# A change to a kernel

A Trainium2 kernel in raw Bass. Each change is traced through the code before it is run; then its result is given, and at the end why.

## The inputs

From the reference program:

~~~python
D_MODEL = 1024
BATCH = 1
SEQ = 256
DEPTH = 2
CTX_LEN = 256
GRID_W = 64
N_EVEN = (DEPTH + 1) // 2
N_ODD = DEPTH // 2
DEEPNORM_ALPHA = (2.0 * DEPTH) ** 0.25
DEEPNORM_BETA = (8.0 * DEPTH) ** -0.25
LN_EPS = 1e-5
RMS_EPS = 1e-6
N_MOD = 9
D_FF = 2816
MACARON_WEIGHT = 0.5
GDN_HEADS = 4
GDN_HEAD_DIM = 128
GDN_WIDTH = GDN_HEADS * GDN_HEAD_DIM
GDN_CONV = 5
GDN_CHUNK = 64
CONV_CH = D_MODEL // 2
CONV_WIDTH = 31
EVEN_SPLITS = (3 * GDN_WIDTH, 4 * GDN_WIDTH, 4 * GDN_WIDTH + 4 * GDN_HEADS)
EVEN_IN = 4 * GDN_WIDTH + 4 * GDN_HEADS + 2 * CONV_CH
EVEN_OUT = GDN_WIDTH + CONV_CH
ATT_HEADS = 8
ATT_KV_HEADS = 2
ATT_GROUP = ATT_HEADS // ATT_KV_HEADS
ATT_HEAD_DIM = 128
ATT_BLOCK = 128
ROPE_THETA = 10000.0
ODD_IN = (ATT_HEADS + 2 * ATT_KV_HEADS) * ATT_HEAD_DIM
ODD_OUT = ATT_HEADS * ATT_HEAD_DIM
HEAD_DIM = 64
A_HEADS = 8
B_HEADS = 8
M_HEADS = 4
M_HEAD_DIM = 128
BRANCH_WIDTH = 512
N_BRANCH = 3
MOBA_BLOCK = 256
MOBA_TOPK = 3
IDX_HEADS = 8
IDX_DIM = 64
def setup_inputs(seed=0):
    out = dict(first_inputs(seed))
    for name, value in second_inputs(seed + 1).items():
        if name != "x":
            out[name + "_2"] = value
    return out
def setup_inputs(seed=0):
    import zlib
    import numpy as np
    out = dict(_drawn_inputs(seed))
    spreads = {}
    factors = {'ctx': 4.92,
     'ada_b': 4.662,
     'gdn_a_log': 4.968,
     'gdn_dt_bias': 3.319,
     'gdn_out_norm': 8.0,
     'cf_dw_bias': 8.0,
     'cf_ln_g': 8.0,
     'cf_ln_b': 8.0,
     'attn_q_norm': 8.0,
     'attn_k_norm': 8.0,
     'norm_g_2': 4.277,
     'mem_norm_g_2': 8.0,
     'final_g_2': 2.722}
    for name, (base, spread) in spreads.items():
        noise = np.random.default_rng([zlib.crc32(name.encode()), seed]).standard_normal(out[name].shape)
        drawn = base * np.exp(spread * noise) if base else spread * noise
        out[name] = __import__('jax').numpy.asarray(drawn.astype(out[name].dtype))
    for name, factor in factors.items():
        out[name] = (out[name] * factor).astype(out[name].dtype)
    return out
~~~

## The kernel

This version passes the check below. Parts that the changes do not touch are left out, as marked.

~~~python
from contextlib import ExitStack
import numpy as np
import concourse.bass as bass
from concourse import mybir
F32 = mybir.dt.float32
F32R = mybir.dt.float32r
ALU = mybir.AluOpType
ACTF = mybir.ActivationFunctionType
AXX = mybir.AxisListType.X
MUL, ADD, SUB = ALU.mult, ALU.add, ALU.subtract
D, T, L = 1024, 512, 256
KD = D // 128
# ... lines 13 to 27 left out
def param_list():
# ... lines 29 to 39 left out
    for l in range(2):
# ... lines 41 to 45 left out
        add(f"mnorm2_{l}", 8, lambda a, l=l: cols(a["mem_norm_g_2"][l]))
# ... lines 47 to 102 left out
    C, S, R = np.ones((128, L)), np.zeros((128, L)), np.zeros((128, 128))
# ... lines 104 to 140 left out
    def sig(self, *key, by=None, also=None, n=1):
        name = by or SEMAPHORE.get(key[0], key[0])
        self.total[name] = self.total.get(name, 0) + n
        for k in (key, also):
            if k:
                self.at[k] = (name, self.total[name])
        return self.sems.get(name), n
    def done(self, *key):
        name, value = self.at[key] if self.sems else (None, 0)
        return self.sems.get(name), value
# ... lines 151 to 159 left out
    def wait_ge(self, sem, value):
        if sem is not None and self.seen.get(sem.name, 0) < value:
            self.seen[sem.name] = value
            self.eng.wait_ge(sem, value)
    def all(self, steps, done):
        for key in steps:
            self.wait_ge(*done(*key))
class Rot:
    def __init__(self, bufs):
        self.bufs, self.free, self.i = bufs, [[] for _ in bufs], -1
# ... lines 170 to 172 left out
        free, self.free[self.i] = self.free[self.i], None
        return self.bufs[self.i], free, self.i
    def give(self, i, *steps):
        self.free[i] = list(steps)
def halves(n):
    return [(0, 0, 256), (1, 256, 512)] if n == T else [(0, 0, n)]
def build(nc, nch, W, PRM, CST, XT, MT, OUT, stage="all"):
    ctx = ExitStack()
    with ctx:
# ... lines 182 to 185 left out
        X = sb("X", KD * T)
# ... lines 187 to 197 left out
        arow = sb("arow", 1024)
# ... lines 199 to 205 left out
        def P(name, a=0, b=None):
            t, o, w = at[name]
            return t[:, o + a:o + (w if b is None else b)]
# ... lines 209 to 221 left out
        MX = [X[:, k * T + 256:(k + 1) * T] for k in range(KD)]
        XM = [(R(k * T, T), R((KD + k) * T, T)) for k in range(KD)]
        wk = [work[:, 512 * i:512 * i + 512] for i in range(9)]
        accS, accQ, w_mean, w_rstd = wk[5:9]
# ... lines 226 to 236 left out
        R1, R2 = accS, B(20720, 512)
# ... lines 238 to 240 left out
        S = [B(18672 + d * 512, 512) for d in range(2)]
# ... lines 242 to 244 left out
        lane = [[(B(LN0 + d * 1024, 256), B(LN0 + d * 1024 + 256, 512), accQ[:, 0:256] if d else B(LN0 + 768, 256)) for d in range(2)],
                [(w_[:, 0:256], arow[:, 512 * d:512 * d + 512], w_[:, 256:512]) for d, w_ in enumerate((w_mean, w_rstd))]]
# ... lines 247 to 262 left out
        sig, done = signals.sig, signals.done
        tiles, side, ends, kinds, split_halves, split_at = [], [], set(), [], [], {}
        CUT = ("cut",)
        def order():
# ... lines 267 to 272 left out
            arows = Rot([arow[:, 0:512], arow[:, 512:1024]])
            gens, later, trickle, fillers, lower = [], [], [], [], []
            def new():
                pos["n"] += 1
                return pos["n"]
# ... lines 278 to 371 left out
            def by_token(key, name, idx, c0, w, xs, src, out, need, between=None):
# ... lines 373 to 378 left out
                for i in range(len(xs)):
                    yield "evacuate", key + (i,), out[i], both[i][0][:, 0:w], [key] + need
                    banks.give(both[i][2], ("evac",) + key + (i,))
                return [("evac",) + key + (i,) for i in range(len(xs))]
            def dual(raw, hi, lo, need, eng="pool"):
                u = new()
                yield "dual", u, raw, hi, lo, need, eng
                if eng == "pool":
                    pos["pool_before"] = ("dlo", u)
                return "dlo", u
            def spread(n, col, need):
                b, free, bi = banks.get()
                u = new()
                yield "spread", u, b, col, n, need + free
                return b, ("spread", u), bi
            def columns(n, squares):
                b, free, bi = banks.get()
                col, cfree, ci = cols_.get()
                u = new()
                yield "colsum", u, b, squares, n, free
                return u, b, bi, col, cfree, ci
            def root(n, c, scale, eps):
                u, b, bi, col, cfree, ci = c
                nb = n // 128
                yield "root", u, col[:, 0:nb], sums_in(b, nb), scale, eps, [("colsum", u)] + cfree
# ... lines 404 to 410 left out
            class Sums:
# ... lines 412 to 415 left out
                def acc(self, eng, dst, src, copy, need):
                    u = new()
# ... lines 418 to 421 left out
                def add(self, ap, need, last=False):
                    sq, free, i = sqs.get()
                    sq = sq[:, 0:self.n]
                    u = new()
# ... lines 426 to 432 left out
                    if not self.both and self.count % 2 == 0:
                        self.p = yield from self.acc("dve", accS, sq, self.count == 2, [("sq", u)] + self.p)
                        sqs.give(i, *self.p)
                        return
                    if self.both:
                        self.s = yield from self.acc(eng, accS, ap, first, need + self.s)
                    self.q = yield from self.acc(eng, accQ, sq, first, [("sq", u)] + self.q)
                    sqs.give(i, *self.q)
                def mean(self, count, eps):
                    n, nb = self.n, self.n // 128
                    bs, sfree, si = banks.get()
                    us = new()
                    yield "colsum", us, bs, [(accS, self.s)] + self.last, n, sfree
                    c = yield from columns(n, [(accQ, self.q)] + self.last_sq)
                    sqs.give(self.sq_at, ("colsum", c[0]))
                    u, b, bi, col, cfree, ci = c
                    pos["colsum"] = ("colsum", u)
# ... lines 450 to 455 left out
                def finish(self, count, eps, fills=(0, 0, 0), between=None):
                    n, nb = self.n, self.n // 128
                    if not self.both:
                        yield from fill(fills[0])
                        c = yield from columns(n, [(accQ, self.q), (accS, self.p)] + self.last_sq)
                        sqs.give(self.sq_at, ("colsum", c[0]))
                        pos["colsum"] = ("colsum", c[0])
# ... lines 463 to 480 left out
            def first_groups(ms, parts):
                G, Bc = (sm(16).rearrange("p (m s) -> p m s", s=2) for _ in range(2))
                def turn(e, row, ri):
# ... lines 484 to 486 left out
                    arows.give(ri, ("ada_t", 0, e))
# ... lines 488 to 493 left out
                def parted(k):
                    m, mi = split.pop(k)
                    t = yield from dual(m, *XM[k], [("first_mod", k)], "dve")
# ... lines 497 to 503 left out
                row, rfree, ri = arows.get()
                for e in range(2):
                    if e:
                        before, row, rfree, ri = (row, ri), *arows.get()
# ... lines 508 to 523 left out
                parts += [one_by_one(k, turn(1, row, ri) if k == 3 else ()) for k in range(2, KD)]
# ... lines 525 to 591 left out
            def norm_cols(g, b, l, i_shift, i_scale):
                G, Bc = (sm(16).rearrange("p (m s) -> p m s", s=2) for _ in range(2))
                u = new()
# ... lines 595 to 597 left out
            def gate_cols(l, i, half):
                gt = sm(16).rearrange("p (m s) -> p m s", s=2)
                u = new()
# ... lines 601 to 603 left out
            def residual(key, bank, bi, k, n, gate, sums, xneed):
                u = new()
                yield "residual", u, k, n, bank, gate[0], [key, gate[1]], xneed
                banks.give(bi, ("res_x", u))
                def squares():
                    return sums.add(Xt[k][:, 0:n], [("res_x", u)], k == KD - 1)
# ... lines 610 to 613 left out
            class Norm:
                def __init__(self, n, keep, g, b, nxt):
                    self.n, self.keep, self.g, self.b, self.nxt, self.u = n, keep, g, b, nxt, new()
# ... lines 617 to 620 left out
                def chain(self, sums):
                    self.need = sums.q
                    self.mean, self.r = yield from sums.finish(D, "eps5")
                def tile(self, k):
# ... lines 625 to 634 left out
                    t = yield from dual(m[:, 0:n], XM[k][0][:, 0:n], XM[k][1][:, 0:n], self.read[k])
# ... lines 636 to 649 left out
            def next_norm(n, keep, sums, g, b, nxt):
                norm = Norm(n, keep, g, b, nxt)
                yield from norm.chain(sums)
                return norm.xs, norm
            class Squares:
                def __init__(self, n, eps):
                    self.n, self.u = n, new()
# ... lines 657 to 661 left out
                def finish(self, count, eps, fills=(0, 0, 0), between=None):
                    c = "whole", self.b, self.bi, self.col, self.cfree, self.ci
                    pos["colsum"] = ("colsum", "whole")
# ... lines 665 to 671 left out
            def layer_norm(n, sums, g, b):
                pos["pool"] = True
                c, mean = yield from sums.mean(D, "eps5")
                u, col = c[0], c[3]
                yield "ln_sub", u, 0, n, mean[0], [mean[1]] + sums.q
# ... lines 677 to 679 left out
                for k in range(1, KD):
                    yield "ln_sub", u, k, n, mean[0], [mean[1]] + sums.q
# ... lines 682 to 699 left out
            def ffn(f, n, xs, ms, ln, nxt, early=(), late=(), free=(), parts=()):
# ... lines 701 to 720 left out
                for m in range(KF):
# ... lines 722 to 734 left out
                    h = yield from dual(t[:, 0:n], H[m][0], H[m][1], [("glu", f, m)])
# ... lines 736 to 749 left out
                sums = Sums(n, need=[pos["colsum"]] if "colsum" in pos else [])
                srcm = []
                for k in range(KD):
                    if f == 3 and k < 4:
                        yield from scaled_later(1, MN1, [("mem_v", 0)], (2 * k, 2 * k + 1), srcm)
                    b, bi = yield from linear(("down", f, k), tile_of("ffn_w_down", (l, j), 128 * k), [(H[m][0], H[m][1], [hs[m]]) for m in range(KF)], n)
                    yield from residual(("down", f, k), b, bi, k, n, gate, sums, xs[k])
                pos["auto"] = None
                yield from drain()
                if not nxt:
                    fillers.append(keys_between(1, srcm, [("attn_out", KD - 1)]))
                    return (yield from layer_norm(n, sums, *ln))
                nxt = yield from norm_cols(*nxt)
                return (yield from next_norm(n, T if f < 2 else L, sums, *ln, nxt))
# ... lines 764 to 775 left out
            def conformer_norm(freed, srcs, spread_banks):
                sums = Sums(T, need=freed + [("qe", 3, 1)])
                for m in range(4):
                    yield from sums.add(CF[m], [("conformer", 30, m)], m == 3)
                    yield CUT
                bs, sfree, si = banks.get()
                us = new()
                yield "colsum", us, bs, [(accS, sums.s)] + sums.last, T, sfree
                u, b, bi, col, cfree, ci = yield from columns(T, [(accQ, sums.q)] + sums.last_sq)
                sqs.give(sums.sq_at, ("colsum", u))
                pos["cf_sums"] = ("colsum", u)
# ... lines 787 to 796 left out
                r, rkey, ri = yield from spread(T, col[:, 8:12], [("inv", "cf")])
                cols_.give(ci, rkey)
                yield CUT
                def norm(m):
                    yield "conformer_norm", m, mean, mkey, r, rkey
                def silu(m):
                    w, free, i = tmps.get()
                    yield "conformer_silu", m, w, free
                    t = yield from dual(w, CM[m][0], CM[m][1], [("cf_silu", m), ("qe", 3, 1)])
# ... lines 806 to 814 left out
                spread_banks[:] = [mi, ri]
                yield "sqrt_table",
            def l2norm(m):
                sq, free, i = sqs.get()
                u = new()
                yield "square", u, sq, QK[m], [("qkv", m)] + free
                def stats_():
                    c = yield from columns(T, [(sq, [("sq", u)])])
                    sqs.give(i, ("colsum", c[0]))
                    yield from root(T, c, *((128.0, "eps128") if m < 4 else (1.0, "eps6")))
                    def product():
                        r, key, ri = yield from root_spread(T, c)
                        yield "qk_unit", m, r, key
                        banks.give(ri, ("qk", m))
                    later.append(product)
                later.append(stats_)
            def even_mixer(xs, ms):
                f0 = [("down", 0, KD - 1), pos["colsum"]]
                CP = Rot([two(B(26864 + i * 520, 520)) for i in range(2)])
                yield "pads", CP.bufs, f0
# ... lines 835 to 839 left out
                yield "gates_in", bab, f0
# ... lines 841 to 859 left out
                def conv_silu():
                    while silu:
                        m, ac, ai = silu.pop()
                        yield "conv_silu", m, ac, (QK + V)[m], f0
# ... lines 864 to 875 left out
                def z_of(m):
                    b, bi = yield from linear(("z", m), tile_of("even_w_in", (0,), 1536 + 128 * m), src, T)
                    yield "z_silu", m, b, f0
                    banks.give(bi, ("sz", m))
                taken = [[f0, f0], [f0, f0]]
# ... lines 881 to 947 left out
                def ending(h):
                    for d in range(2):
                        yield "scale_u", h, d
# ... lines 951 to 981 left out
                for h in range(4):
                    side = sides(h)
                    for lv in (2, 4, 8, 16, 32):
                        for d in range(2):
                            b, free, bi = banks.get()
                            yield "level_p", h, d, lv, b, free
# ... lines 988 to 990 left out
                        for d in range(2):
                            b, free, bi = banks.get()
                            yield "level_u", h, d, lv, b, free
# ... lines 994 to 1020 left out
                def head_norm(ts):
                    for t in ts:
# ... lines 1023 to 1025 left out
                        yield "head_sums", t, sq, hcol[:, 4 * t:4 * t + 4], hfree
# ... lines 1027 to 1029 left out
                    yield "head_inverse", ts, hcol[:, 4 * ts[0]:4 * ts[0] + 8]
                    for t in ts:
                        yield "head_scale", t, hcol[:, 4 * t:4 * t + 4], ts
                    yield CUT
                def own(s):
                    both = [banks.get() for _ in range(2)]
                    yield "scan_own", s, both[0][0], both[1][0], both[0][1] + both[1][1]
# ... lines 1037 to 1041 left out
                cln, early = conformer_norm(fs, srcs, spread_banks), None
                scan_banks, taken_banks = [], {}
                aside = Rot([arow[:, 0:512], arow[:, 512:1024]])
                for s in range(8):
                    bw = [banks.get() for _ in range(2)] if s else []
                    scan_banks[:] = [x[2] for x in bw]
                    for d, (bank, free, bi) in enumerate(bw):
                        yield "scan_v", s, d, bank, free
                    if s == 1:
                        yield from cstep(1, True)
                    if s < 7:
                        kt, ki = keys
                        for d in range(2):
                            b, free, bi = banks.get()
                            yield "scan_s", s, d, b, free, kt
# ... lines 1057 to 1060 left out
                    for d, (bank, free, bi) in enumerate(bw):
# ... lines 1062 to 1065 left out
                        yield "scan_out", s, d, bank, c in seen, ot if apart else None, ofree + fs if apart else [], pos["pool_before"]
# ... lines 1067 to 1087 left out
                def heads(k):
# ... lines 1089 to 1093 left out
                    if 3 <= k < 7:
# ... lines 1095 to 1097 left out
                        r, rfree, ri = tmps.get()
                        yield "head_out", h, r, b, rfree
                        banks.give(bi, ("ho", h))
                        t = yield from dual(r, HM[h][0], HM[h][1], [("ho", h)] + fm, "dve")
                        tmps.give(ri, t)
# ... lines 1103 to 1106 left out
                sums = Sums(T, need=fm + [pos["cf_sums"]])
# ... lines 1108 to 1115 left out
                for k in range(KD):
# ... lines 1117 to 1120 left out
                    yield from residual(("out", k), b, bi, k, T, gate, sums, xs[k])
                nxt = yield from norm_cols("ln_g01", "ln_b01", 0, 6, 7)
                return (yield from next_norm(T, T, sums, "ln_g01", "ln_b01", nxt))
            def attend(items, PB, PT):
                def scores(its):
                    entries, res = [], []
                    for it in its:
# ... lines 1128 to 1130 left out
                        u = new()
                        entries.append((u, it, b, free, p, pfree, st, sfree))
                        res.append((it, (u, p, pi), bi, si))
                    yield "scores", entries
# ... lines 1135 to 1138 left out
                    def exponents():
                        yield "softmax", entries
# ... lines 1141 to 1161 left out
                def values_two(first, second):
                    pair = [(it, u, pt) for it, (u, pt, _) in (first, second)]
                    b, free, bi = banks.get()
                    u = new()
# ... lines 1166 to 1175 left out
                while a or c or n < len(slots):
# ... lines 1177 to 1185 left out
                    if n < len(slots) and slots[n]:
                        exponents = yield from scores(slots[n])
                    n += 1
                    yield CUT
            def rope(raw, need, names, out, ofree, release, u=None):
                u = u or new()
                def now():
                    b, free, bi = banks.get()
                    t, tfree, ti = tmps.get()
                    yield "rope", u, b, free, raw, need, names, t, tfree, out, ofree
                    banks.give(bi, ("rope_s", u))
                    tmps.give(ti, ("rope", u))
                    release(("rope", u))
                later.append(now)
                return "rope", u
            def tiles_at(a, n=4, w=256):
# ... lines 1202 to 1223 stand in the diff
                banks.give(bi, ("evac", "km", l, m))
            def keys_between(l, srcm, need):
                for m in range(4):
                    bank, free, bi = banks.get()
                    for k, (hi, lo, xneed) in enumerate(srcm):
                        tile = yield from take(tile_of("w_mem_kv_2", (l,), 128 * m)(k))
                        yield "linear", ("mem_k", l, m), bank, free, k, KD, tile, (hi, lo), xneed, L
                        if k % 2 and k < KD - 1:
                            yield CUT
                    yield "evacuate", ("km", l, m), KM[l][m], bank[:, 0:L], [("mem_k", l, m)] + need
                    banks.give(bi, ("evac", "km", l, m))
                    yield CUT
            def memory_values(l, srcm, need, between=None):
                return (yield from by_token(("mem_v", l), "w_mem_kv_2", (l,), 512, 512, [(0, 128), (128, 256)], srcm, VM, need, between))
            def odd_mixer(xs, ms):
                first, first_q, second = yield from side_by_side(
                    [("attn_in", m) for m in (8, 0, 9)], [tile_of("attn_w_in", (0,), 128 * m) for m in (8, 0, 9)], [(*XM[k], ms.m[k]) for k in range(KD)], (T, L, T), ms.between)
                yield from run_later()
                f0 = [("down", 2, KD - 1), pos["colsum"]]
                Q = [B(8192 + h * 256, 256) for h in range(8)]
                K = [B(10240 + h * 512, 512) for h in range(2)]
                VK = [B(11264 + k * 256, 256) for k in range(4)]
                QS, root_of = [sm(2) for _ in range(8)], {}
                O = [(R(12288 + h * 256, 256), R(14336 + h * 256, 256)) for h in range(8)]
                PB = Rot([B(16384 + i * 512, 512) for i in range(3)])
# ... lines 1249 to 1255 stand in the diff
                                                    [(XM[k][0][:, 0:n], XM[k][1][:, 0:n], ms.m[k]) for k in range(KD)], n))
                    sq, free, i = sqs.get()
                    u = new()
                    yield "square", u, sq[:, 0:n], b[:, 0:n], [("attn_in", m)] + free
                    u2 = f"head{m}"
                    if m < 8:
                        raw, wfree, wi_ = raws.get()
                        yield "head_gain", u2, raw[:, 0:n], b[:, 0:n], g, [("attn_in", m)] + wfree + f0
                        if bi is not None:
                            banks.give(bi, ("sq", u), ("hu", u2))
                        later.append(lambda: query_roots(m, n, sq, i, u))
                        rope(raw, [("hu", u2)], ("rotT", "ropeC", "ropeS"), dst, f0, lambda t: raws.give(wi_, t), u2)
                        return
                    def stats_():
                        c = yield from columns(n, [(sq, [("sq", u)])])
                        sqs.give(i, ("colsum", c[0]))
                        yield from root(n, c, 1.0 / 128, "eps6")
                        later.append(lambda: product(c))
                    def product(c):
                        b2, key, i2 = yield from root_spread(n, c)
                        r, rfree, ri = tmps.get()
                        raw, wfree, wi_ = raws.get()
                        yield "head_unit", u2, n, r[:, 0:n], b2[:, 0:n], [key] + rfree, raw[:, 0:n], b[:, 0:n], g, wfree + f0
# ... lines 1279 to 1281 left out
                        tmps.give(ri, ("hu", u2))
                        rest = []
                        if n > L:
                            yield "head_rest", u2, dst[:, L:n], raw[:, L:n], f0
                            rest = [("hrest", u2)]
                        rope(raw, [("hu", u2)], ("rotT", "ropeC", "ropeS"), dst, f0, lambda t: raws.give(wi_, t, *rest), u2)
                    later.append(stats_)
                def query_roots(m, n, sq, i, u):
                    c, b, bi, col, cfree, ci = yield from columns(n, [(sq, [("sq", u)])])
                    sqs.give(i, ("colsum", c))
                    yield "root", c, col[:, 0:2], sums_in(b, 2), 1.0, "eps128", [("colsum", c)] + cfree
# ... lines 1293 to 1297 left out
                sums = Sums(L, both=False, need=f0)
                xs4 = [(i * 128, i * 128 + 128) for i in range(4)]
                srcv = [(*XM[k], ms.m[k]) for k in range(KD)]
                yield from headnorm(9, T, "kn", K[1], second)
                def between(k):
                    if k in (1, 3, 5):
                        yield from run_later()
                    if k == 1:
                        yield from headnorm(0, 256, "qn", Q[0], first_q)
                    if k >= 2:
                        for i in ((0, 1, 2), (3, 4), (5, 6), (7,), (), ())[k - 2]:
# ... lines 1309 to 1317 stand in the diff
                            def sink(o, t, h=h, i=i):
                                hi, lo = (x[:, i * 128:(i + 1) * 128] for x in O[h])
                                tO[h, i] = yield from dual(o, hi, lo, [t], "dve")
                                return tO[h, i]
                            g = h // 4
                            yield {"spans": [(0, 512)], "q": [Q[h][:, i * 128:(i + 1) * 128]], "k": K[g], "need": [("rope", f"head{h}"), ("rope", f"head{8 + g}"), ("hrest", f"head{8 + g}")],
                                   "scale": (QS[h][:, i:i + 1], lambda h=h: root_of[h]), "mask": None, "v": [VK[k][:, g * 128:(g + 1) * 128] for k in range(4)],
                                   "vneed": tV, "rows": slice(0, 128), "sink": sink}
                tO = {}
                gens.append(attend(zip(items()), PB, PT))
# ... lines 1328 to 1335 stand in the diff
                    if h < 8:
                        yield from headnorm(h, 256, "qn", Q[h])
                        yield from pump()
                yield from flush()
# ... lines 1340 to 1346 stand in the diff
                    b, bi = yield from linear(("attn_out", k), tile_of("attn_w_out", (0,), 128 * k), srcs, L)
                    yield from residual(("attn_out", k), b, bi, k, L, gate, sums, xs[k])
                nxt = yield from norm_cols("ln_g11", "ln_b11", 1, 6, 7)
                return (yield from next_norm(L, L, sums, "ln_g11", "ln_b11", nxt))
            def odd_values(xs4, src, VK, need, between):
                both = [banks.get() for _ in range(4)]
                for k in range(KD):
                    yield from between(k)
                    tile = yield from take([("attn_w_in", (0,), 128 * k, 128, 1280, 256, 0)], 256)
                    yield "by_token", ("attn_v",), [b[0][:, 0:256] for b in both], sum((b[1] for b in both), []), k, tile, xs4, src[k]
                yield from flush()
                for i in range(4):
                    yield "evacuate", ("attn_v", i), VK[i], both[i][0][:, 0:256], [("attn_v",)] + need
                    banks.give(both[i][2], ("evac", "attn_v", i))
                return [("evac", "attn_v", i) for i in range(4)]
            def second_block(xs, tsum):
# ... lines 1363 to 1375 left out
                for l in range(2):
                    fl = [("w_out", 0, KD - 1)] if l else [("down", 3, KD - 1), pos["colsum"]]
                    f_mn = [("mem_v", 1)] if l else [("mem_k", 1, 3)]
                    if l:
                        fillers.append(memory_values(l, srcm, fl, lambda: iter((CUT,))))
# ... lines 1381 to 1386 left out
                    def rms_tile(k):
                        r, key, ri = r_of
                        if k < KD:
                            t_, free, i = tmps.get()
                            yield "rms_scale", l, k, t_[:, 0:L], r[:, 0:L], [key] + free
                            t = yield from dual(t_[:, 0:L], *HH[k], [("rms", l, k)] + fl)
                            tmps.give(i, t)
                            src[k][2].append(t)
                            if k == KD - 1:
                                banks.give(ri, ("rms", l, KD - 1))
# ... lines 1397 to 1404 left out
                    tKM = [("evac", "km", l, m) for m in range(4)]
                    tVM = [("evac", "mem_v", l, i) for i in range(2)]
                    def proj(piece, m):
                        return linear(("proj", l, piece, m), tile_of("w_in_2", (l,), OFF2[piece] + 128 * m), src, L)
                    def roped(key, b, bi, dst, need):
                        raw, free, i = sqs.get()
                        yield "evacuate", key, raw[:, 0:L], b[:, 0:L], [key] + free
                        banks.give(bi, ("evac",) + key)
                        return rope(raw, [("evac",) + key], ("prT", "prC", "prS"), dst, need, lambda t: sqs.give(i, t))
# ... lines 1414 to 1441 left out
                    yield "evacuate", ("index_weights", l), wt[0:8, 0:L], b[0:8, 0:L], [("wi_mm", l)] + wfree
                    banks.give(bi, ("evac", "index_weights", l))
# ... lines 1444 to 1451 left out
                    def index():
                        yield "index_start", l, IDX, fl
                        for m in range(4):
# ... lines 1455 to 1459 left out
                            for h, q, k, (b, free, bi), (rl, rfree, ri) in heads:
                                banks.give(bi, ("relu", l, h))
                                tmps.give(ri, ("idx", l, h))
# ... lines 1463 to 1469 left out
                    def branch_heads(Q, tQ, K, tK, V, tV, G, tG, Y, tY, mask, mneed):
                        for h in range(8):
                            rows_ = slice(64 * (h % 2), 64 * (h % 2) + 64)
                            m = h // 2
                            def sink(o, t, m=m):
                                w, free, i = tmps.get()
                                u = new()
                                yield "gate_out", u, w[:, 0:L], o, G[m], [t, tG[m]] + free
                                def parts():
                                    x = yield from dual(w[:, 0:L], *Y[m], [("gate_out", u)] + fl + f_mn, "dve")
# ... lines 1480 to 1511 left out
                    def memory_heads():
                        for h in range(4):
                            def sink(o, t, h=h):
                                w, free, i = tmps.get()
                                u = new()
                                yield "gate_out", u, w[:, 0:L], o, GM[h], [t, tGM[h]] + free
                                x = yield from dual(w[:, 0:L], *YM[h], [("gate_out", u)] + fl + f_mn)
# ... lines 1519 to 1540 left out
                    t_mg, srcm = [], []
                    fmg = [tY[0][-1], tY[1][-1], tY[2][-1]]
                    for m in range(KD):
# ... lines 1544 to 1551 left out
                        def parts(m=m, acc=acc, ai=ai):
                            x = yield from dual(acc, *MG[m], [("merge", l, m, 2)] + fmg)
# ... lines 1554 to 1557 left out
                    tsum = Sums(L, both=False, need=[pos["colsum"]])
                    yield "sqrt_table",
                    for k in range(KD):
                        if l == 0 and k < 4:
                            yield from scaled_later(1, MN1, [("branch", 0, KD - 1, 2)], (2 * k, 2 * k + 1), srcm)
# ... lines 1563 to 1571 left out
                r, key, ri = yield from tsum.finish(D, "eps6")
# ... lines 1573 to 1592 left out
        for _ in order():
# ... lines 1594 to 1654 left out
        def tensor_program(pe, w):
# ... lines 1656 to 1726 left out
            def colsum(u, b, squares, n, free):
# ... lines 1728 to 1733 left out
                ins.then_inc(*sig("colsum", u))
# ... lines 1735 to 1740 left out
            def square_sum(u, k, b, sq, n, need, free):
# ... lines 1742 to 1746 left out
                ins.then_inc(*sig("square_sum", u, k, also=("colsum", "whole") if k == KD - 1 else None))
# ... lines 1748 to 1822 left out
            def level_p(h, d, lv, b, free):
# ... lines 1824 to 1832 left out
            def level_u(h, d, lv, b, free):
# ... lines 1834 to 1863 left out
            def scan_v(s, d, bank, free):
# ... lines 1865 to 1873 left out
            def scan_s(s, d, b, free, kt):
# ... lines 1875 to 1882 left out
            def scan_own(s, b0, b1, free):
# ... lines 1884 to 1902 left out
            def scores(entries):
# ... lines 1904 to 1907 left out
                for i, (s0, s1) in enumerate(spans):
                    for u, it, b, *_ in entries:
                        ins = pe.matmul(b[:, s0:s1], it["q"][i], it["k"][:, 0:s1 - s0], start=True, stop=True)
                        if i == len(spans) - 1:
                            ins.then_inc(*sig("scores", u))
# ... lines 1913 to 1954 left out
            def index_turn(l, wt, b, free, fl):
                w.wait_ge(*done("evac", "index_weights", l))
# ... lines 1957 to 1969 left out
            run({f.__name__: f for f in (
                tables, linear, linear_hi, linear_lo, by_token, ada, ada_raw, ada_turn, colsum, square_sum, warm, spread, gate_columns, tail_columns, turn_kv,
                gram, gate_rows, unit_turn, decays, level_p, level_u, u_values, w_keys, scan_v, scan_s, scan_own, head_turn,
                scores, probs_turn, values, values_two, rope, index_weights, index_turn, index_heads)})
        def scalar_program(act, w):
# ... lines 1975 to 1996 left out
            def dual(u, raw, hi, lo, need, eng):
                w.all(need, done)
                act.activation(hi, raw, ACTF.Copy).then_inc(*sig("dhi", u))
            def evacuate(key, out, b, need):
                w.all(need, done)
                act.activation(out, b, ACTF.Copy).then_inc(*sig("evac", *key))
# ... lines 2003 to 2046 left out
            def gates_in(bab, f0):
                w.wait_ge(*done("ab"))
                w.all(f0, done)
# ... lines 2050 to 2060 left out
            def conv_silu(m, ac, dst, f0):
                w.wait_ge(*done("conv", m))
                w.all(f0, done)
# ... lines 2064 to 2068 left out
            def z_silu(m, b, f0):
                w.wait_ge(*done("z", m))
                w.all(f0, done)
# ... lines 2072 to 2118 left out
            def scan_out(s, d, bank, again, apart, free, before):
# ... lines 2120 to 2150 left out
            def head_unit(u, n, r, b2, need, raw, b, g, wfree):
                w.all(need, done)
                act.activation(r, b2, ACTF.Copy).then_inc(*sig("hu_r", u))
            def softmax(entries):
# ... lines 2155 to 2171 left out
            def index_heads(l, heads, need, IDX):
                for h, q, k, (b, free, bi), (rl, rfree, ri) in heads:
# ... lines 2174 to 2176 left out
            run({f.__name__: f for f in (
                tables, start, ada_load, cond_load, cond_silu, split_hi, dual, evacuate, ada_row, square, root, deviation, sqrt_table, first_scale, glu, ln_mod, ln_shift, ln_update,
                gates_in, gates_exp, gates_ratio, short_conv, conv_silu, conv_glu, z_silu, tail_columns, turn_kv, decay, unit_turn, decays, q_copy,
                u_values, w_keys, tail_keys, scan_out, head_squares, conformer_silu, head_root, head_gain, head_unit, softmax, probs_turn, gated, index_heads)})
        def vector_program(dve, w):
# ... lines 2182 to 2190 left out
            def start():
# ... lines 2192 to 2195 left out
                dve.memset(arow[:, :], 0.0).then_inc(*sig("arow_0"))
# ... lines 2197 to 2209 left out
            def dual(u, raw, hi, lo, need, eng):
                if eng == "dve":
                    w.wait_ge(*done("dhi", u))
                    dve.tensor_tensor(lo, raw, hi, SUB).then_inc(*sig("dlo", u, by="dlo_dve"))
# ... lines 2214 to 2240 left out
            def moments(u, us, bs, b, col, nb, count, cfree):
                m, v = col[:, 0:nb], col[:, 4:4 + nb]
                w.wait_ge(*done("colsum", us))
# ... lines 2244 to 2248 left out
                w.wait_ge(*done("colsum", u))
# ... lines 2250 to 2313 left out
            def gates_in(bab, f0):
                w.wait_ge(*done("ab"))
                w.all(f0, done)
# ... lines 2317 to 2421 left out
            def level_p(h, d, lv, b, free):
# ... lines 2423 to 2427 left out
            def level_u(h, d, lv, b, free):
# ... lines 2429 to 2432 left out
            def scale_u(h, d):
# ... lines 2434 to 2439 left out
            def scan_v(s, d, bank, free):
# ... lines 2441 to 2444 left out
            def scan_s(s, d, b, free, kt):
# ... lines 2446 to 2456 left out
            def scan_out(s, d, bank, again, apart, free, before):
# ... lines 2458 to 2466 left out
            def scan_own(s, b0, b1, free):
# ... lines 2468 to 2474 left out
            def conformer_norm(m, mean, mkey, r, rkey):
# ... lines 2476 to 2480 left out
            def head_sums(t, sq, col, need):
# ... lines 2482 to 2484 left out
            def head_inverse(ts, col):
                w.wait_ge(*done("hsd", ts[0]))
                dve.reciprocal(col, col).then_inc(*sig("hinv", ts[0]))
            def head_scale(t, col, ts):
                w.wait_ge(*done("hinv", ts[0]))
                o4 = o_tok[t].rearrange("p (h n) -> p h n", h=4)
                dve.tensor_tensor(o4, o4, col.unsqueeze(2).broadcast_to([128, 4, 128]), MUL).then_inc(*sig("hscale", t))
            def head_out(h, r, b, need):
                w.wait_ge(*done("hturn", h))
                w.all(need, done)
                w.wait_ge(*done("sz", h))
                r4, b4, z4 = (x.rearrange("p (t q i) -> p t q i", q=2, i=64) for x in (r, b, SZ[h]))
# ... lines 2497 to 2509 stand in the diff
                dve.scalar_tensor_tensor(raw, b, P(g), r, MUL, MUL).then_inc(*sig("hu", u))
            def scores(entries):
                for u, it, b, free, p, pfree, st, sfree in entries:
                    src, n, spans = b, len(it["q"]), it["spans"]
                    w.wait_ge(*done("scores", u))
                    w.all(sfree, done)
                    if it["mask"]:
                        mask, need = it["mask"]
                        w.all(pfree, done)
                        w.all(need, done)
                        dve.tensor_tensor(p[:, 0:384], b[:, 0:384], mask, ADD).then_inc(*sig("masked", u))
# ... lines 2521 to 2533 left out
            def softmax(entries):
# ... lines 2535 to 2556 left out
            def index_heads(l, heads, need, IDX):
                w.wait_ge(*done("wi", l))
                for h, q, k, (b, free, bi), (rl, rfree, ri) in heads:
# ... lines 2560 to 2595 left out
                w.wait_ge(*done("merge", l, m, n - 1))
                dve.tensor_tensor(acc, acc, t, ADD).then_inc(*sig("merge", l, m, n))
            def add_x(l, k, b):
                x = Xt[k][:, 0:L]
                w.wait_ge(*done("w_out", l, k))
                dve.tensor_tensor(x, x, b, ADD).then_inc(*sig("x2", l, k))
            def final(k, r, key):
                x = Xt[k][:, 0:L]
                w.wait_ge(*done(*key))
                dve.scalar_tensor_tensor(x, x, P("fin_g", k, k + 1), r, MUL, MUL).then_inc(*sig("final", k))
            run({f.__name__: f for f in (
# ... lines 2607 to 2613 stand in the diff
                w.wait_ge(*done("prm"))
                w.wait_ge(*done("cst"))
            def split_lo(h, use):
                if use and split_at[h] % 2:
                    w.wait_ge(*done("hi", h))
                    pool.tensor_tensor(lo_half(h), raw_half(h), hi_half(h), SUB).then_inc(*sig("lo", h, by="lo_pool"))
            def dual(u, raw, hi, lo, need, eng):
                if eng == "pool":
                    w.wait_ge(*done("dhi", u))
                    pool.tensor_tensor(lo, raw, hi, SUB).then_inc(*sig("dlo", u, by="dlo_pool"))
            def acc_pool(u, dst, src, copy, need):
# ... lines 2625 to 2627 left out
            def pads(cps, f0):
                w.all(f0, done)
# ... lines 2630 to 2658 left out
            def scan_out(s, d, bank, again, apart, free, before):
# ... lines 2660 to 2680 left out
            run({f.__name__: f for f in (tables, split_lo, dual, acc_pool, pads, decay, decayed, unit, tail_keys, scan_out,
# ... lines 2682 to 2738 left out
~~~

## The check

Each version is built for the chip and then run in the instruction-level simulator with its race detector on. The run must end, and the outputs must be finite and agree with the reference within bounds. A version can fail by a data race, a semaphore race, a deadlock, NaN or inf, wrong values, a read of memory that it has not written, or a refusal by the build. The simulator fills memory that was never written with NaN and refuses most reads of bytes that still belong to an earlier tile.

## Change 1, to the kernel above

~~~diff
--- before.py
+++ after.py
@@ -1202,22 +1202,16 @@
                 return [B(a + i * w, w) for i in range(n)]
             KM, VM = [tiles_at(21760), [arow[:, i * 256:(i + 1) * 256] for i in range(4)]], tiles_at(22784, 2, 512)
             MN1 = [(R(23808 + i * 256, 256), R(25856 + i * 256, 256)) for i in range(KD)]
-            mem_ready = [("mem_unit", k) for k in range(KD)]
             def scaled_later(l, MN, need, ks, srcm):
                 for k in ks:
                     t_, free, i = tmps.get()
                     u = new()
-                    yield "mem_scale", u, l, k, t_[:, 0:L], free
+                    yield "mem_scale", u, l, k, t_[:, 0:L], w_mean[:, 0:L], free + [("evac", "mem_r")]
                     def parts(k=k, t_=t_, i=i, u=u):
                         t = yield from dual(t_[:, 0:L], *MN[k], [("mem_scale", u)] + need)
                         tmps.give(i, t)
                         srcm.append((*MN[k], [t]))
                     later.append(parts)
-            def scaled_memory(l, MN, raw, need, k):
-                u = new()
-                yield "mem_scale", u, l, k, raw[k], need
-                t = yield from dual(raw[k], *MN[k], [("mem_scale", u)] + need)
-                return (*MN[k], [t])
             def memory_keys(l, m, srcm, need):
                 b, bi = yield from linear(("mem_k", l, m), tile_of("w_mem_kv_2", (l,), 128 * m), srcm, L)
                 yield "evacuate", ("km", l, m), KM[l][m], b[:, 0:L], [("mem_k", l, m)] + need
@@ -1249,7 +1243,7 @@
                 PT = Rot([B(17920 + i * 512, 512) for i in range(3)])
                 raws = Rot([B(19456 + i * 512, 512) for i in range(3)])
                 MN = [(R(23808 + i * 256, 256), R(25856 + i * 256, 256)) for i in range(8)]
-                MR = [w_[:, i * 256:(i + 1) * 256] for w_, n in ((arow, 4), (w_mean, 2), (w_rstd, 2)) for i in range(n)]
+                MR = [w_[:, i * 256:(i + 1) * 256] for w_, n in ((arow, 4), (w_rstd, 2), (accS, 2)) for i in range(n)]
                 yield "load_memory", sum(ms.read, [])
                 def headnorm(m, n, g, dst, r=None):
                     b, bi = r or (yield from linear(("attn_in", m), tile_of("attn_w_in", (0,), 128 * m),
@@ -1309,9 +1303,11 @@
                             yield from sums.add(MX[i], [("m",)], i == KD - 1)
                 tV = yield from odd_values(xs4, srcv, VK, f0, between)
                 r, key, ri = yield from sums.finish(D, "eps6")
+                scaled = [new() for _ in range(KD)]
                 for k in range(KD):
-                    yield "mem_unit", k, r[:, 0:L], key
-                banks.give(ri, ("mem_unit", KD - 1))
+                    yield "mem_scale", scaled[k], 0, k, MR[k], r[:, 0:L], [key] + f0
+                yield "evacuate", ("mem_r",), w_mean[:, 0:L], r[:, 0:L], [key]
+                banks.give(ri, ("mem_scale", scaled[KD - 1]), ("evac", "mem_r"))
                 def items():
                     for h in range(8):
                         for i in range(2):
@@ -1328,8 +1324,9 @@
                 srcm = []
                 for h in range(1, 5):
                     yield from headnorm(h, 256, "qn", Q[h])
-                    for k in (2 * h - 2, 2 * h - 1):
-                        srcm.append((yield from scaled_memory(0, MN, MR, f0, k)))
+                    for k in ((0, 1, 2), (3, 4, 5), (6, 7), ())[h - 1]:
+                        t = yield from dual(MR[k], *MN[k], [("mem_scale", scaled[k])] + f0)
+                        srcm.append((*MN[k], [t]))
                 for h in range(5, 9):
                     yield from memory_keys(0, h - 5, srcm, f0)
                     yield from pump()
@@ -1340,7 +1337,7 @@
                 yield from memory_values(0, srcm, f0, pump)
                 yield from drain()
                 gate = yield from gate_cols(1, 5, 1.0)
-                sums = Sums(L, need=[pos["colsum"]])
+                sums = Sums(L, need=[pos["colsum"]] + srcm[6][2] + srcm[7][2])
                 yield "sqrt_table",
                 srcs = [(*O[h], [tO[h, 0], tO[h, 1]]) for h in range(8)]
                 for k in range(KD):
@@ -2497,13 +2494,9 @@
                 for q in range(2):
                     ins = dve.scalar_tensor_tensor(r4[:, :, q], b4[:, :, 1 - q], P("onorm"), z4[:, :, q], MUL, MUL)
                 ins.then_inc(*sig("ho", h))
-            def mem_unit(k, r, key):
-                w.wait_ge(*done(*key))
-                dve.tensor_tensor(MX[k], MX[k], r, MUL).then_inc(*sig("mem_unit", k))
-            def mem_scale(u, l, k, t, free):
-                w.wait_ge(*done("mem_unit", k))
-                w.all(free, done)
-                dve.tensor_scalar(t, MX[k], P(f"mnorm2_{l}", k, k + 1), None, MUL).then_inc(*sig("mem_scale", u))
+            def mem_scale(u, l, k, t, r, need):
+                w.all(need, done)
+                dve.scalar_tensor_tensor(t, MX[k], P(f"mnorm2_{l}", k, k + 1), r, MUL, MUL).then_inc(*sig("mem_scale", u))
             def head_unit(u, n, r, b2, need, raw, b, g, wfree):
                 w.wait_ge(*done("hu_r", u))
                 w.all(wfree, done)
@@ -2607,7 +2600,7 @@
                 tables, start, split_lo, dual, ada_turn, ada_vec, ada_mod, acc_dve, moments, inverse, norm_cols, gate_cols, residual, glu, first_mod, ln_sub, ln_mul,
                 ln_mod, alpha_cols, ln_gain, gates_in, gates_exp, gates_ratio, gates_series0, gates_series1, gates_series2, gates_scan, gates_back,
                 gates_rest, short_conv, qk_unit, conv_glu, conformer, gate_columns, tail_columns, decay, decayed, unit,
-                level_p, level_u, scale_u, scan_v, scan_s, scan_out, scan_own, conformer_norm, head_sums, head_inverse, head_scale, head_out, mem_unit, mem_scale, head_unit, scores, softmax,
+                level_p, level_u, scale_u, scan_v, scan_s, scan_out, scan_own, conformer_norm, head_sums, head_inverse, head_scale, head_out, mem_scale, head_unit, scores, softmax,
                 rope, rms_scale, index_turn, index_heads, top8, select, gate_out, merge, add_x, final)})
         def gpsimd_program(pool, w):
             def tables():
~~~

### Trace

1. Hunks, in order.
- H1: `mem_ready` and `scaled_memory` go. `scaled_later` now passes `w_mean[:, 0:L]` as a factor and adds `("evac", "mem_r")` to its need.
- H2: MR becomes arow x4, w_rstd x2, accS x2 (before: arow, w_mean, w_rstd).
- H3: eight `mem_unit` steps become eight `mem_scale` steps writing MR[k], plus one `evacuate` of r into w_mean. The bank `ri` is released by two keys.
- H4: the duals of MR[k] are spread 3, 3, 2, 0 over h = 1..4.
- H5: the attn_out `Sums` also needs `srcm[6][2] + srcm[7][2]`.
- H6: `mem_unit` goes and `mem_scale` becomes one `scalar_tensor_tensor`.
- H7: the vector dispatch list loses `mem_unit`.

2. H6, names and arithmetic. Before, MX[k] was multiplied by r in place and then by the mnorm2_l column. Now t = (MX[k] * P) * r in one step, with MX left raw. Does a later reader expect the scaled MX? The printed readers are the square sums, which run before r exists, and `mem_scale` itself. Layer 0 multiplies by r from the bank and layer 1 by its copy, so both get x * g * r. Only rounding changes. The step yields `"mem_scale", u, l, k, t, r, need`, which matches the six parameters, in both places. No printed use of `mem_unit` survives: `scaled_later` reached it only through the old `mem_scale` body.

3. Operand rules. In H3, MX[k] is SBUF, the per-partition column is a pointer, r is PSUM and the output is SBUF. The Trainium skill (PSUM) allows a VectorE instruction one tensor input from PSUM, and there is one. All start at partition 0, so two SBUF inputs in `scaled_later` (MX[k], w_mean) share a quadrant. Shapes are 128 x 256 throughout; MX is `X[:, k*T+256:(k+1)*T]`, 256 wide.

4. H3, slots. MR[0..3] = arow columns 0, 256, 512, 768; MR[4], MR[5] = w_rstd halves; MR[6], MR[7] = accS halves at 0 and 256. Is accS still being read when k=6 writes it? The memory `Sums(L, both=False)` sums even squares into accS[:, 0:256], and `columns(n, [(accQ, self.q), (accS, self.p)] + self.last_sq)` has the PE read it. The write waits `[key] + f0`. The printed chain for r is colsum, then a root needing `("colsum", u)`, then the spread. So key comes after the colsum read. MR[7], columns 256 to 511, was last used by the T-wide sums of ffn 2, whose colsum is in f0.

5. arow and w_rstd are written earlier than before. What guards them? Both versions use f0 for these writes. Between the new place and the duals stand headnorms (raws, Q, all `B(...)` regions) with sqs and tmps, and small columns. The contents of sqs and tmps are set in left-out lines, but neither could have held arow or w_rstd safely in the old version while MR was live there. accS is the new one; as an accumulator it cannot sensibly be a rotation slot either, since square tiles are added into it while sqs is in use.

6. MX reads. The DVE reads MX[k] after key. Its DMA arrival `("m",)` is awaited by every `sums.add(MX[i], [("m",)], ...)`, which precedes the colsum and hence key. Ordered transitively.

7. H4 by hand. h=1: k=0,1,2; h=2: k=3,4,5; h=3: k=6,7; h=4: none. Indices 0..7, appended in order, so srcm[6] and srcm[7] are k=6 and 7. Each dual needs `("mem_scale", scaled[k])` and f0. ACT copies MR[k] into hi and signals dhi; pool waits dhi, then subtracts and signals dlo. `memory_keys` starts at h=5 with all eight entries. MN[k] is written under the same f0 as before.

8. H5. accS is next written by the attn_out sums. Its need holds the dlo tokens for k=6 and 7, and each dlo follows the ACT read through `w.wait_ge(*done("dhi", u))`. `acc(eng, accS, ap, first, need + self.s)` carries the start list in `self.s`, if the left-out constructor stores need there as its callers assume. T-wide users of accS come earlier, never between.

9. The reuse of arow as KM[1]. `keys_between(1, ...)` evacuates after `("attn_out", KD - 1)` and after mem_k 1. That matmul reads MN1, filled after `("mem_v", 0)`, which read every MN[k], so the duals reading arow are finished.

10. The copy of r. `evacuate` with key `("mem_r",)` signals `sig("evac", "mem_r")`, the same key that `scaled_later` awaits. Its destination w_mean is guarded by key only; the sums were started with need=f0, so key already follows f0, the guard the old MR used for w_mean. The bank is given back with both `("mem_scale", scaled[7])` and `("evac", "mem_r")`. The DVE signals its eight steps in order, so the last covers the first.

11. ACT reads bank ri at the same time as DVE, since both wait only on key. The Trainium skill (PSUM) says two different engines on one bank and quadrant collide, reads against reads included. So on silicon this is a hazard. Does the check see it? Two reads are not a data race in the usual sense. The passing `gates_in` exists on both ACT and DVE, each with `w.wait_ge(*done("ab"))` and `w.all(f0, done)` before it touches its operands, given one PSUM-looking `bab`; its bodies are left out. This suggests, without proving, that simultaneous reads are accepted. It stays an open risk.

12. Does w_mean survive until layer 1? It is read in ffn 3 (k<4, tiles 0..7) and again in layer 0's w_out loop of `second_block`. Printed writers of w_mean: `lane` in the even mixer, which is earlier. LayerNorm's mean could land there by name. Printed code passes mean as a bank: `conformer_norm` keeps `[mi, ri]` as bank indices, and `mean` takes a bank for bs. `finish` lines 463 to 480 and the setup of `second_block` are left out, so this is not fully closed.

13. Hang check. ACT's copy waits on a PE spread that depends only on earlier steps, ACT roots among them. DVE's eight steps wait on the same spread and on f0, all earlier in every queue. The bank's next taker waits on both, and neither depends on that taker. No cycle.

14. Weighing. Every printed dependence closes. The riskiest new access is accS holding MR[6] and MR[7], closed by `sums = Sums(L, need=[pos["colsum"]] + srcm[6][2] + srcm[7][2])`. What remains is the concurrent ACT and DVE read of the r bank, which would show as B, and an unseen overwrite of w_mean, as F or B. The forecast is that the version passes.

Verdict before the run: it passes the check (chance of passing: 70 in 100).

### Result

The version failed with a data race.

~~~text
PsumBankConflict: PSUM bank conflict (core 0): Activation READ(ps5) and the earlier DVE READ(ps5) both use PSUM bank 5, partitions 0-31, and nothing orders them: the earlier instruction is DVE instruction #2167 and engine Activation is only synchronized with DVE instructions through #2159.
Prior Instruction I-27470 : DVE TensorScalarPtr out=[dt.float32@work_set+2816:[[4608, 128], [1, 256]]] in=[dt.float32@X_set+3840:[[4096, 128], [1, 256]], dt.float32@prm_set+159:[[505, 128], [1, 1]], dt.float32@ps5_set:[[512, 128], [1, 256]]] op0=AluOpType.mult reverse0=False op1=AluOpType.mult reverse1=False apply_transpose=False is_tensor_scalar_addr=False is_scalar_tensor_tensor=True is_tensor_tensor_scan=False negate_second_output=False  update:S[mem_scale]++1
Current Instruction I-21459 : ACT Activation wait:S[spread]>=21 out=[dt.float32@work_set+3584:[[4608, 128], [1, 256]]] in=[dt.float32@ps5_set:[[512, 128], [1, 256]], 0, 1, 0] func=ActivationFunctionType.Copy  update:S[evac]++1
~~~

## Trying a fix

Step 11 found it: the Activation copy of `r` to `work_set+3584` (`w_mean`) and DVE #2167, the k=7 `mem_scale` to `work_set+2816` (`MR[7]`), read bank 5 unordered. #2159 precedes all eight scales. The copy must wait for the last scale, already in the bank's release.

~~~diff
--- before.py
+++ after.py
@@ -1307,5 +1307,5 @@
                 for k in range(KD):
                     yield "mem_scale", scaled[k], 0, k, MR[k], r[:, 0:L], [key] + f0
-                yield "evacuate", ("mem_r",), w_mean[:, 0:L], r[:, 0:L], [key]
+                yield "evacuate", ("mem_r",), w_mean[:, 0:L], r[:, 0:L], [key, ("mem_scale", scaled[KD - 1])]
                 banks.give(ri, ("mem_scale", scaled[KD - 1]), ("evac", "mem_r"))
                 def items():
~~~

DVE signals its eight scales in order, so waiting for the last orders the copy after every DVE read of the bank. Those scales stand earlier in the order and wait only for `key` and `f0`, so no cycle arises. The bank release already names both readers. The remaining risk is a left-out norm step that overwrites `w_mean` before `scaled_later` reads it, or another fault hidden behind this one. Chance of passing: 80 in 100.

The patched version passed the check.

The run confirms that the copy's wait for the last `mem_scale` removes the reported conflict; the patched version was not run on a chip. The patch cures the fault, since bank `r` now has its two readers in order. It gives up the overlap of the ACT copy with the eight DVE scales: ACT's later queue entries stand behind that wait. Every part of the change stays.

## Why change 1 failed

The rule that decides is in the message and on the Trainium skill's PSUM page: two engines on one bank and quadrant at once conflict, reads against reads included. A chip would be harmed whenever the reads overlap: `PSUM_COLLISION` and mostly wrong data for the readers. Before the change, the printed readers of bank `r` here were the `mem_unit` steps, all on DVE, so its queue kept them apart.

The trace in hindsight. Step 11 found the very pair and the rule, then let it go: "Two reads are not a data race in the usual sense" and "This suggests, without proving, that simultaneous reads are accepted". The support was `gates_in`, whose bodies are left out; matching waits on two engines show nothing about which bank each reads or when.

The printed lines settled the pair. `evacuate` does only `w.all(need, done)` with `[key]`, and `mem_scale` signals a semaphore that this need never names. The check also counts a PSUM bank conflict as a data race.

On bank `r`, steps 10 and 13 asked only whether the bank's next taker waits for both readers, not whether the readers wait for each other. Step 14 then ranked accS as the riskiest access, though step 11 held an unclosed one.

Step 12's doubt about w_mean applies equally to the patched version, which keeps that copy and its later readers; it passed, so no such fault showed.

To carry over. When a change adds an access to a PSUM bank from a second engine, look for a wait that orders it, in either direction, against the first engine's accesses to the same quadrants of that bank, reads included. A shared wait on the producer, or a release that names both readers, does not order them.
